# A change to a kernel

A Trainium2 kernel in raw Bass. Each change is traced through the code before it is run; then its result is given, and at the end why.

## The inputs

From the reference program:

~~~python
D_MODEL = 1024
BATCH = 1
SEQ = 256
DEPTH = 2
DEC_BATCH = 1
DEC_SEQ = 256
PAST_LEN = 128
HEAD_DIM = 64
N_Q_HEADS = 8
N_KV_HEADS = 2
Q_PER_KV = N_Q_HEADS // N_KV_HEADS
ATTN_WIDTH = N_Q_HEADS * HEAD_DIM
KV_WIDTH = N_KV_HEADS * HEAD_DIM
WINDOW = 128
ATTN_BLOCK = 128
KEY_SPAN = ATTN_BLOCK + 2 * WINDOW
ROPE_THETA = 10000.0
SSD_HEADS = 16
SSD_HEAD_DIM = 64
SSD_WIDTH = SSD_HEADS * SSD_HEAD_DIM
SSD_GROUPS = 2
SSD_HEADS_PER_GROUP = SSD_HEADS // SSD_GROUPS
SSD_STATE = 128
SSD_CONV = 5
SSD_CHUNK = 128
XBC_WIDTH = SSD_WIDTH + 2 * SSD_GROUPS * SSD_STATE
MIX_WIDTH = ATTN_WIDTH + SSD_WIDTH
IN_PROJ_WIDTH = ATTN_WIDTH + 2 * KV_WIDTH + SSD_WIDTH + XBC_WIDTH + 2 * SSD_HEADS
D_FF = 2816
FFN_CONV = 3
DEEPNORM_ALPHA = (2 * DEPTH) ** 0.25
DEEPNORM_BETA = (8 * DEPTH) ** -0.25
EPS = 1e-5
MASK_VALUE = -1e30
kernel_name = "hymba_style_bidir_ssd_swa_encoder"
_drawn_inputs = setup_inputs
def setup_inputs(seed: int = 0) -> dict:
    key = jax.random.key(seed)
    ks = jax.random.split(key, 24)
    f32 = jnp.float32
    nrm = lambda k, shape: jax.random.normal(k, shape, dtype=f32)
    dt0 = jnp.exp(jax.random.uniform(ks[9], (DEPTH, 2, SSD_HEADS), dtype=f32,
                                     minval=math.log(1e-3), maxval=math.log(1e-1)))
    return {
        "x_prompt": nrm(ks[0], (BATCH, SEQ, D_MODEL)),
        "x_sample": nrm(ks[1], (DEC_BATCH, DEC_SEQ, D_MODEL)),
        "ln_in_g": 1.0 + 0.02 * nrm(ks[2], (D_MODEL,)),
        "ln_in_b": 0.02 * nrm(ks[3], (D_MODEL,)),
        "w_in": nrm(ks[4], (DEPTH, D_MODEL, IN_PROJ_WIDTH)) * D_MODEL ** -0.5,
        "attn_sink": 0.5 * nrm(ks[5], (DEPTH, N_Q_HEADS)),
        "ssd_conv_w": nrm(ks[6], (DEPTH, SSD_CONV, XBC_WIDTH)) * SSD_CONV ** -0.5,
        "ssd_conv_b": 0.02 * nrm(ks[7], (DEPTH, XBC_WIDTH)),
        "ssd_a_log": jnp.log(jax.random.uniform(ks[8], (DEPTH, 2, SSD_HEADS), dtype=f32, minval=1.0, maxval=16.0)),
        "ssd_dt_bias": dt0 + jnp.log(-jnp.expm1(-dt0)),
        "ssd_d": 1.0 + 0.02 * nrm(ks[10], (DEPTH, SSD_HEADS)),
        "ssd_norm_g": 1.0 + 0.02 * nrm(ks[11], (DEPTH, SSD_WIDTH)),
        "w_out": nrm(ks[12], (DEPTH, MIX_WIDTH, D_MODEL)) * (MIX_WIDTH ** -0.5 * DEEPNORM_BETA),
        "ln1_g": 1.0 + 0.02 * nrm(ks[13], (DEPTH, D_MODEL)),
        "ln1_b": 0.02 * nrm(ks[14], (DEPTH, D_MODEL)),
        "w_up": nrm(ks[15], (DEPTH, D_MODEL, 2 * D_FF)) * D_MODEL ** -0.5,
        "ffn_conv_w": nrm(ks[16], (DEPTH, FFN_CONV, D_FF)) * FFN_CONV ** -0.5,
        "ffn_conv_b": 0.02 * nrm(ks[17], (DEPTH, D_FF)),
        "w_down": nrm(ks[18], (DEPTH, D_FF, D_MODEL)) * (D_FF ** -0.5 * DEEPNORM_BETA),
        "ln2_g": 1.0 + 0.02 * nrm(ks[19], (DEPTH, D_MODEL)),
        "ln2_b": 0.02 * nrm(ks[20], (DEPTH, D_MODEL)),
    }
def setup_inputs(seed=0):
    import zlib
    import numpy as np
    out = dict(_drawn_inputs(seed))
    spreads = {}
    factors = {'attn_sink': 8.0,
     'ssd_conv_b': 4.431,
     'ssd_d': 8.0,
     'ssd_norm_g': 6.741,
     'ffn_conv_b': 8.0}
    for name, (base, spread) in spreads.items():
        noise = np.random.default_rng([zlib.crc32(name.encode()), seed]).standard_normal(out[name].shape)
        drawn = base * np.exp(spread * noise) if base else spread * noise
        out[name] = __import__('jax').numpy.asarray(drawn.astype(out[name].dtype))
    for name, factor in factors.items():
        out[name] = (out[name] * factor).astype(out[name].dtype)
    return out
~~~

## The kernel

This version passes the check below. Parts that the changes do not touch are left out, as marked.

~~~python
from contextlib import ExitStack
import numpy as np
import concourse.bass as bass
from concourse import mybir
F32 = mybir.dt.float32
F32R = mybir.dt.float32r
ALU = mybir.AluOpType
ACT = mybir.ActivationFunctionType
AX_X = mybir.AxisListType.X
P = 128
DEPTH, D_MODEL, SEQ, NSEQ = 2, 1024, 256, 2
TOK = NSEQ * SEQ
BLK = 128
NBLK = TOK // BLK
HEAD = 64
QPK = 4
SSD_HEADS, SSD_WIDTH, STATE = 16, 1024, 128
HPG = 8
D_FF = 2816
CT = D_MODEL // P
FT = D_FF // P
ALPHA = (2 * DEPTH) ** 0.25
EPS = 1e-5
MASK = -1e30
SCALE = HEAD ** -0.5
U_DT = 0
U_CONV = 1
N_CONV = 12
U_K, U_V, U_Q = 13, 14, 15
U_Z = 19
U_OUT = 27
N_OUT = 12
U_UP = U_OUT + N_OUT
U_DOWN = U_UP + 2 * FT
UNITS = U_DOWN + FT
RING = 3
assert UNITS % RING == 0 and U_UP % RING == 0
TURNS = UNITS // RING
PM = {}
PF = {}
def _columns(table, widths):
    at = 0
    for name, w in widths:
        table[name] = (at, at + w)
        at += w
    return at
PM_W = _columns(PM, [("conv_w", N_CONV * 5), ("conv_b", N_CONV), ("norm_g", CT), ("sink", 8),
                     ("a_log", 32), ("dt_bias", 32), ("d", SSD_HEADS)])
PF_W = _columns(PF, [("conv_w", FT * 3), ("conv_b", FT), ("ln1_g", CT), ("ln1_b", CT),
                     ("ln2_g", CT), ("ln2_b", CT)])
CN = {}
CN_W = _columns(CN, [("ident", P), ("avg", P), ("upper", P), ("lower", P), ("after", P),
                     ("before", P), ("rot", P), ("cos", SEQ), ("sin", SEQ), ("eps", 1),
                     ("ln_g", CT), ("ln_b", CT)])
SEGS = [(t, g, d) for t in range(NBLK) for g in range(2) for d in range(2)]
ATTN = [(t, g) for t in range(NBLK) for g in range(2)]
SEG_SLOTS = {15: [0], 16: [1], 17: [2, 3], 18: [4], 19: [5, 6], 20: [7], 21: [8, 9], 22: [10],
# ... lines 58 to 77 left out
def mixer_schedule():
    steps = [("G", 0)]
    for n in range(U_OUT + 3):
        if n + 1 < U_OUT:
            steps.append(("G", n + 1))
        if n < U_OUT:
            steps.append(("E", n))
        if U_CONV <= n - 1 < U_CONV + N_CONV:
            steps.append(("SILU", n - 1 - U_CONV))
        if n == 0:
            steps += [("DTT", 0), ("SP", 0)]
        if n == 2:
            steps.append(("SM", 0))
        if n == 6:
            steps += [("CB", 0), ("CB", 1)]
        j = n - 2 - U_CONV
        if j in (0, 1) or 4 <= j < N_CONV:
            steps.append(("T", j))
        if n - 1 == U_V:
            steps.append(("VT", 0))
        if n - 1 == U_K:
            steps.append(("ROT", 4))
        if U_Q <= n - 1 < U_Q + 4:
            steps.append(("ROT", n - 1 - U_Q))
        if 20 <= n - 2 < 28:
            steps.append(("AV", n - 22))
        if n == 14:
            steps.append(("SA", 0))
        for k in SEG_SLOTS.get(n, []):
            steps += seg_steps(k)
        if 20 <= n - 1 < 28:
            steps.append(("AP", n - 21))
        if n == 23:
            steps += [("YT", (t, 0)) for t in range(NBLK - 1)]
        if n == 26:
            steps += [("YT", (3, 0))]
        if n == 27:
            steps += [("YT", (t, 1)) for t in range(NBLK)]
        if 20 <= n < 28:
            steps.append(("AS", n - 20))
        if n < U_OUT:
            steps.append(("S", n + RING))
    steps += [("RS", c) for c in range(CT)]
    steps += [("RMS", 0)]
    for u in range(U_OUT, U_UP):
        steps.append(("G", u))
        if u - U_OUT >= 1:
            steps.append(("RN", u - U_OUT - 1)) if u - U_OUT - 1 < CT else None
        steps.append(("S", u + RING))
    return steps
SCHED = mixer_schedule()
LINKS = 14 + 1 + 5 + 8 + 5 * 8 + 1
def trunk(nc, x_t, units, pm_d, pf_d, cn_d, y_t):
    ctx = ExitStack()
    with ctx:
        def sb(name, shape, dt=F32):
            return ctx.enter_context(nc.sbuf_tensor(name, shape, dt))
        def sem(name):
            return ctx.enter_context(nc.semaphore(name))
        cn = sb("cn", [P, CN_W])
        pm = sb("pm", [P, PM_W])
        pf = sb("pf", [P, PF_W])
# ... lines 140 to 142 left out
        hhi = sb("hhi", [P, CT, TOK], F32R)
        hlo = sb("hlo", [P, CT, TOK], F32R)
# ... lines 145 to 150 left out
        KB = 1024
# ... lines 152 to 155 left out
        def at(name, kb, shape, dtype=F32, start=None):
            return nc.alloc_sbuf_tensor_at(name, shape, dtype, offset=(base if start is None else start) + int(kb * KB))
# ... lines 158 to 171 left out
        ahi = at("ahi", 42, [P, N_OUT, TOK], F32R)
        alo = at("alo", 66, [P, N_OUT, TOK], F32R)
# ... lines 174 to 183 left out
        gcv = at("gcv", 88, [P, TOK])
        gsg = at("gsg", 90, [P, TOK])
        guf = at("guf", 92, [P, TOK])
        ps = ctx.enter_context(nc.psum_tensor("ps", [P, 8, 512], F32))
        def f(view):
            return view.bitcast(F32)
        def cst(name, lo=0, hi=None):
            a, b = CN[name]
            return cn[:, a + lo:(b if hi is None else a + hi)]
        def pmc(name, lo=0, hi=None):
            a, b = PM[name]
            return pm[:, a + lo:(b if hi is None else a + hi)]
        ident = cst("ident")
        cn_loaded, x_loaded = sem("cn_loaded"), sem("x_loaded")
        pm_loaded, pf_loaded = sem("pm_loaded"), sem("pf_loaded")
        raw_loaded = [sem(f"raw_loaded{k}") for k in range(RING)]
        unit_hi, unit_split, unit_used = sem("unit_hi"), sem("unit_split"), sem("unit_used")
# ... lines 201 to 217 left out
        h_rebuilt, acc_done, res_done = sem("h_rebuilt"), sem("acc_done"), sem("res_done")
        ln_mean, ln_cent, ln_sq, ln_sqmm = sem("ln_mean"), sem("ln_cent"), sem("ln_sq"), sem("ln_sqmm")
        ln_rstd = sem("ln_rstd")
        ln_std, ln_scaled, ln_hi, ln_h, h_ready = sem("ln_std"), sem("ln_scaled"), sem("ln_hi"), sem("ln_h"), sem("h_ready")
        glu_center, glu_taps, glu_silu = sem("glu_center"), sem("glu_taps"), sem("glu_silu")
        glu_done, glu_hi, glu_ready = sem("glu_done"), sem("glu_hi"), sem("glu_ready")
        aux_use, y_use = {}, {}
        aux_free, y_free = [], []
        aux_counted, y_counted = {}, {}
        def take(use, free, counted, key, releases, counts=True):
            use[key] = len(free)
            free.append(releases)
            if counts:
                counted[key] = len(counted) + 1
        n_t = 0
        for what, i in SCHED:
# ... lines 234 to 266 left out
        AUX_N, Y_N = len(aux_counted), len(y_counted)
        t_index = {i: n + 1 for n, i in enumerate(i for what, i in SCHED if what == "T")}
        gated_index = {i: n + 1 for n, i in enumerate(i for what, i in SCHED if what == "YT")}
        def aux_bank(key):
            return 6 + aux_use[key] % 2
        def y_bank(key):
            return 4 + y_use[key] % 2
        def wait_aux_free(eng, L, key):
            n = aux_use[key] - 2
            if n >= 0:
                for s, per, count in aux_free[n]:
                    eng.wait_ge(s, L * per + count)
        def wait_y_free(eng, L, key):
            n = y_use[key] - 2
            if n >= 0:
                for s, per, count in y_free[n]:
                    eng.wait_ge(s, L * per + count)
        def wait_aux_full(eng, L, key):
            eng.wait_ge(aux_full, L * AUX_N + aux_counted[key])
        def wait_y_full(eng, L, key):
            eng.wait_ge(y_full, L * Y_N + y_counted[key])
        ACC_ORDER = [4, 5, 6, 7, 0, 1, 2, 3]
        block = ctx.enter_context(nc.Block())
        @block.sync
        def _(sp_eng):
            sp_eng.dma_start(h[:], x_t).then_inc(x_loaded, 16)
            for j in range(RING):
                sp_eng.dma_start(raw[:, j, :], units[j]).then_inc(raw_loaded[j], 16)
            with sp_eng.Fori(1, DEPTH * TURNS) as g:
                for j in range(RING):
                    sp_eng.wait_ge(unit_split, g * RING + (j - RING + 1))
                    sp_eng.dma_start(raw[:, j, :], units[g * RING + j]).then_inc(raw_loaded[j], 16)
            for j in range(RING):
                sp_eng.wait_ge(unit_split, (DEPTH * TURNS - 1) * RING + j + 1)
                sp_eng.dma_start(raw[:, j, :], units[j]).then_inc(raw_loaded[j], 16)
            for c in range(CT):
                sp_eng.wait_ge(h_ready, 2 * DEPTH * CT + c + 1)
                sp_eng.dma_start(y_t[:, c, :], h[:, c, :]).then_inc(y_stored, 16)
            sp_eng.wait_ge(y_stored, CT * 16)
        @block.gpsimd
        def _(pool):
            pool.dma_start(cn[:], cn_d).then_inc(cn_loaded, 16)
            with pool.Fori(0, DEPTH) as L:
                pool.wait_ge(h_ready, (L * 2 + 1) * CT)
                pool.dma_start(pm[:], pm_d[L]).then_inc(pm_loaded, 16)
                pool.dma_start(pf[:], pf_d[L]).then_inc(pf_loaded, 16)
                pool.wait_ge(pm_loaded, L * 16 + 16)
                for t in range(NBLK):
                    pool.wait_ge(xd_done, L * 8 + 2 * t + 2)
                    v = xs_tm[:, t, :].rearrange("p (h c) -> p h c", c=HEAD)
                    d_b = pmc("d").unsqueeze(2).broadcast_to((P, SSD_HEADS, HEAD))
                    nc.gpsimd.tensor_tensor(v, v, d_b, ALU.mult).then_inc(yd_done, 1)
                for c in range(CT):
                    pool.wait_ge(sl_done, L * CT + c + 1)
                    nc.gpsimd.tensor_tensor(h[:, c, :], f(hhi[:, c, :]), f(hlo[:, c, :]), ALU.add).then_inc(h_rebuilt, 1)
        @block.scalar
        def _(act):
            A = nc.scalar.activation
            def split_hi(turn, slot, first=False):
                act.wait_ge(raw_loaded[slot], turn * 16 + 16)
                A(whi[:, slot, :], raw[:, slot, :], ACT.Copy).then_inc(unit_hi, 1)
            def split_next(L, n, more=0):
                act.wait_ge(unit_used, L * UNITS + n + 1 + more * RING)
                split_hi(L * TURNS + (n // RING + 1) + more, n % RING)
            def layer_norm(idx, L, gam, bet):
                for c in range(CT):
                    act.wait_ge(ln_cent, idx * CT + c + 1)
                    if c >= 2:
                        act.wait_ge(ln_sqmm, idx * CT + c - 1)
                    A(sq[:, c % 2, :], h[:, c, :], ACT.Square).then_inc(ln_sq, 1)
                act.wait_ge(ln_sqmm, idx * CT + CT)
                A(std[:], ps[:, 5, :], ACT.Sqrt, bias=cst("eps")).then_inc(ln_std, 1)
                for c in range(CT):
                    act.wait_ge(ln_scaled, idx * CT + c + 1)
                    A(hhi[:, c, :], h[:, c, :], ACT.Identity, bias=bet[:, c:c + 1]).then_inc(ln_hi, 1)
                    act.wait_ge(ln_hi, idx * CT + c + 1)
                    A(h[:, c, :], h[:, c, :], ACT.Identity, bias=bet[:, c:c + 1]).then_inc(ln_h, 1)
            act.wait_ge(cn_loaded, 16)
            for j in range(RING):
                split_hi(0, j)
            layer_norm(0, None, cst("ln_g"), cst("ln_b"))
            with act.Fori(0, DEPTH) as L:
                act.wait_ge(pm_loaded, L * 16 + 16)
                for what, i in SCHED:
                    if what == "S":
                        split_next(L, i - RING)
                    elif what == "E" and i == U_DT:
                        act.wait_ge(unit_used, L * UNITS + i + 1)
                        A(zt[0:32, :], ps[0:32, i % 2, :], ACT.Copy).then_inc(dt_copied, 1)
                    elif what == "E" and i < U_K:
                        j = i - U_CONV
                        act.wait_ge(unit_used, L * UNITS + i + 1)
                        if j >= 2:
                            act.wait_ge(silu_done, L * N_CONV + j - 1)
                        A(cv[:, j % 2, :], ps[:, i % 2, :], ACT.Identity, scale=pmc("conv_w", 5 * j + 2, 5 * j + 3),
                          bias=pmc("conv_b", j, j + 1)).then_inc(conv_center, 1)
                    elif what == "E" and i < U_Z:
                        m = i - U_K
                        act.wait_ge(unit_used, L * UNITS + i + 1)
                        dst = zt[:] if i == U_V else qk[:, 4 if i == U_K else i - U_Q, :]
                        A(dst, ps[:, i % 2, :], ACT.Copy).then_inc(proj_copied, 1)
                    elif what == "E":
                        c = i - U_Z
                        act.wait_ge(unit_used, L * UNITS + i + 1)
                        if c >= 1:
                            act.wait_ge(zs_done, L * CT + c)
                        A(zt[:], ps[:, i % 2, :], ACT.Tanh, scale=0.5).then_inc(tanh_done, 1)
                    elif what == "SILU":
                        act.wait_ge(conv_taps, L * 4 * N_CONV + 4 * i + 4)
# ... lines 376 to 406 left out
                    elif what == "AS":
                        t, g = ATTN[i]
                        c = t % 2
                        for m in range(2):
                            wait_aux_full(act, L, ("AS", i, m))
                            if m == 0:
                                wait_aux_full(act, L, ("AP", i - 1, 1) if i else ("T", 11))
                            src = ps[:, aux_bank(("AS", i, m)), :].rearrange("p (j k) -> p j k", k=SEQ)
                            A(sc[:, 2 * m:2 * m + 2, c * P:(c + 1) * P], src[:, :, c * P:(c + 1) * P],
# ... lines 416 to 438 left out
                    elif what == "RMS":
                        act.wait_ge(rms_mm, L * CT + CT)
                        A(std[:], ps[:, aux_bank(("RS", 0)), :], ACT.Sqrt, bias=cst("eps")).then_inc(rms_std, 1)
                    elif what == "RN":
                        act.wait_ge(ssd_normed, L * CT + i + 1)
                        A(ahi[:, QPK + i, :], zs[:, i, :], ACT.Copy).then_inc(sh_done, 1)
                act.wait_ge(pf_loaded, L * 16 + 16)
                a1, b1 = PF["ln1_b"]
                layer_norm(L * 2 + 1, L, None, pf[:, a1:b1])
                def glu(I, p):
                    n = U_UP + 2 * p
                    off = I * 2 * RING
                    act.wait_ge(unit_used, L * UNITS + off + (n + 1))
                    k = (I * RING + p)
                    w0, _ = PF["conv_w"]
                    v0, _ = PF["conv_b"]
                    A(gcv[:], ps[:, 2 * p, :], ACT.Identity, scale=pf[:, bass.ds(k * 3 + (w0 + 1), 1)],
                      bias=pf[:, bass.ds(k + v0, 1)]).then_inc(glu_center, 1)
                    split_next(L, n, I * 2)
                    act.wait_ge(glu_taps, (L * FT + k + 1) * 2)
                    act.wait_ge(glu_done, L * FT + k + RING)
                    A(gsg[:], gcv[:], ACT.Silu).then_inc(glu_silu, 1)
                    split_next(L, n + 1, I * 2)
                    act.wait_ge(glu_done, L * FT + k + RING + 1)
                    A(uhi[:, bass.ds(k, 1), :].rearrange("p a n -> p (a n)"), guf[:], ACT.Copy).then_inc(glu_hi, 1)
                with act.Fori(0, FT // RING) as I:
                    for p in range(RING):
                        glu(I, p)
                glu(FT // RING, 0)
                with act.Fori(0, FT // RING) as I:
                    for j in range(RING):
                        split_next(L, U_DOWN + j, I)
# ... lines 471 to 474 left out
        def _(pe):
            mm = nc.tensor.matmul
            def three(out, slot, cols, xhi, xlo, start, stop):
                mm(out, whi[:, slot, cols], xhi, start=start, stop=False)
                mm(out, whi[:, slot, cols], xlo, start=False, stop=False)
                return mm(out, wlo[:, slot, cols], xhi, start=False, stop=stop)
            def by_columns(slot, bank, norm=None):
                for c in range(CT):
                    if norm is not None:
                        pe.wait_ge(h_ready, norm * CT + c + 1)
                    last = three(ps[:, bank, :], slot, slice(c * P, (c + 1) * P), hhi[:, c, :], hlo[:, c, :],
                                 c == 0, c == CT - 1)
                last.then_inc(unit_used, 1)
            def by_rows(slot, xhi, xlo, start=False, stop=False, before=None):
                order = ACC_ORDER if stop else range(CT)
                for n, c in enumerate(order):
                    if before and c in before:
                        pe.wait_ge(*before[c])
                    last = three(ps[:, c, :], slot, slice(c * P, (c + 1) * P), xhi, xlo, start, stop)
                    if stop and n < CT - 1:
                        last.then_inc(acc_done, 1)
                last.then_inc(unit_used, 1)
            def layer_norm(idx, res_count):
                for c in range(CT):
                    if res_count is not None and c:
                        pe.wait_ge(res_done, res_count + c + 1)
                    ch = ACC_ORDER[c] if res_count is not None else c
                    if res_count is not None and not c:
                        pe.wait_ge(res_done, res_count + 1)
                    last = mm(ps[:, 4, :], cst("avg"), h[:, ch, :], start=(c == 0), stop=(c == CT - 1))
                last.then_inc(ln_mean, 1)
                for c in range(CT):
                    if c == 0 and res_count is not None:
                        pe.wait_ge(res_done, res_count + 2)
                    pe.wait_ge(ln_sq, idx * CT + c + 1)
                    mm(ps[:, 5, :], cst("avg"), sq[:, c % 2, :], start=(c == 0), stop=(c == CT - 1)).then_inc(ln_sqmm, 1)
            pe.wait_ge(cn_loaded, 16)
            pe.wait_ge(x_loaded, 16)
            layer_norm(0, None)
            with pe.Fori(0, DEPTH) as L:
                for what, i in SCHED:
                    if what == "G" and i < U_OUT:
                        if i == 2:
                            pe.wait_ge(dt_copied, L + 1)
                        elif U_CONV <= i - 2 < U_K:
# ... lines 520 to 522 left out
                        elif i - 2 >= U_Z:
                            pe.wait_ge(zs_done, L * CT + i - 2 - U_Z + 1)
                        pe.wait_ge(unit_split, L * UNITS + i + 1)
                        by_columns(i % RING, i % 2, L * 2 if i == 0 else None)
                    elif what == "G":
                        k = i - U_OUT
                        pe.wait_ge(unit_split, L * UNITS + i + 1)
                        before = {}
                        if k == 0:
# ... lines 532 to 535 left out
                            before = {aux_bank(("RS", 0)): (rms_std, L + 1)}
                        if k >= QPK:
                            pe.wait_ge(sl_done, L * CT + k - QPK + 1)
                        by_rows(i % RING, ahi[:, k, :], alo[:, k, :], k == 0, k == N_OUT - 1, before)
                    elif what == "DTT":
                        pe.wait_ge(dt_copied, L + 1)
                        for t in range(NBLK):
# ... lines 543 to 658 left out
                            wait_aux_free(pe, L, (what, i))
                        mm(ps[:, aux_bank(("RS", 0)), :], cst("avg"), sq[:, i % 2, :], start=(i == 0),
                           stop=(i == CT - 1)).then_inc(rms_mm, 1)
                layer_norm(L * 2 + 1, L * 2 * CT)
                def glu(I, p):
                    k = I * RING + p
                    pe.wait_ge(h_ready, (L * 2 + 2) * CT)
                    pe.wait_ge(glu_done, L * FT + k + 1)
                    for half in range(2):
                        n = U_UP + 2 * p + half
                        pe.wait_ge(unit_split, L * UNITS + I * 2 * RING + (n + 1))
                        by_columns(n % RING, 2 * p + half)
                with pe.Fori(0, FT // RING) as I:
                    for p in range(RING):
                        glu(I, p)
                glu(FT // RING, 0)
                def down(k, n, start=False, stop=False):
                    pe.wait_ge(unit_split, L * UNITS + k + (U_DOWN + 1))
                    pe.wait_ge(glu_ready, L * FT + k + 1)
                    if start:
                        pe.wait_ge(glu_done, L * FT + FT + RING)
                    if isinstance(k, int):
                        xhi, xlo = uhi[:, k, :], ulo[:, k, :]
                    else:
                        xhi = uhi[:, bass.ds(k, 1), :].rearrange("p a n -> p (a n)")
                        xlo = ulo[:, bass.ds(k, 1), :].rearrange("p a n -> p (a n)")
                    by_rows((U_DOWN + n) % RING, xhi, xlo, start, stop)
                down(0, 0, start=True)
                with pe.Fori(0, (FT - 4) // RING) as I:
                    for j in range(RING):
                        down(I * RING + (1 + j), 1 + j)
                for k in range(FT - 3, FT):
                    down(k, k, stop=(k == FT - 1))
                layer_norm(L * 2 + 2, L * 2 * CT + CT)
        @block.vector
        def _(dve):
            V = nc.vector
            def split_lo(slot, count):
                dve.wait_ge(unit_hi, count)
                V.tensor_tensor(wlo[:, slot, :], raw[:, slot, :], f(whi[:, slot, :]), ALU.subtract).then_inc(unit_split, 1)
            def split_next(L, n, more=0):
                split_lo(n % RING, L * UNITS + (n + RING + 1) + more * RING)
            def residual(L, first, acc, rebuilt):
                for n, c in enumerate(ACC_ORDER):
                    if n < CT - 1:
                        dve.wait_ge(acc_done, acc + n + 1)
                    else:
                        dve.wait_ge(unit_used, first)
                    if rebuilt is not None:
                        dve.wait_ge(h_rebuilt, rebuilt + c + 1)
                    V.scalar_tensor_tensor(out=h[:, c, :], in0=h[:, c, :], scalar=ALPHA, in1=ps[:, c, :],
                                           op0=ALU.mult, op1=ALU.add).then_inc(res_done, 1)
            def layer_norm(idx, res_count, gam):
                dve.wait_ge(ln_mean, idx + 1)
                for c in range(CT):
                    V.tensor_tensor(h[:, c, :], h[:, c, :], ps[:, 4, :], ALU.subtract).then_inc(ln_cent, 1)
                dve.wait_ge(ln_std, idx + 1)
                V.reciprocal(std[:], std[:]).then_inc(ln_rstd, 1)
                dve.wait_ge(ln_rstd, idx + 1)
                for c in range(CT):
                    V.scalar_tensor_tensor(out=h[:, c, :], in0=h[:, c, :], scalar=gam[:, c:c + 1], in1=std[:],
                                           op0=ALU.mult, op1=ALU.mult).then_inc(ln_scaled, 1)
                    if c >= 1:
                        low(idx, c - 1)
                low(idx, CT - 1)
            def low(idx, c):
                dve.wait_ge(ln_h, idx * CT + c + 1)
                V.tensor_tensor(hlo[:, c, :], h[:, c, :], f(hhi[:, c, :]), ALU.subtract).then_inc(h_ready, 1)
            dve.sem_inc(glu_done, RING)
            dve.wait_ge(cn_loaded, 16)
            for j in range(RING):
                split_lo(j, j + 1)
            dve.wait_ge(x_loaded, 16)
            layer_norm(0, None, cst("ln_g"))
            with dve.Fori(0, DEPTH) as L:
                count = [0]
                def chain(ins):
                    count[0] += 1
                    ins.then_inc(link, 1)
                    dve.wait_ge(link, L * LINKS + count[0])
                dve.wait_ge(pm_loaded, L * 16 + 16)
                for what, i in SCHED:
                    if what == "S":
                        split_next(L, i - RING)
                    elif what == "E" and U_CONV <= i < U_K:
# ... lines 744 to 747 left out
                        for n, tap in enumerate((0, 1, 3, 4)):
# ... lines 749 to 752 left out
                            V.scalar_tensor_tensor(out=dst[:, :, lo:hi], in0=src[:, :, lo + s:hi + s],
                                                   scalar=pmc("conv_w", 5 * j + tap, 5 * j + tap + 1),
                                                   in1=dst[:, :, lo:hi], op0=ALU.mult, op1=ALU.add).then_inc(conv_taps, 1)
                    elif what == "E" and i >= U_Z:
                        c = i - U_Z
                        dve.wait_ge(tanh_done, L * CT + c + 1)
                        V.scalar_tensor_tensor(out=zs[:, c, :], in0=zt[:], scalar=1.0, in1=ps[:, i % 2, :],
                                               op0=ALU.add, op1=ALU.mult).then_inc(zs_done, 1)
                    elif what == "SP":
                        X, AB, E_, DEN, U1, U2, PL, MX = (sp[:, n, :] for n in range(8))
# ... lines 763 to 866 left out
                    elif what == "AS":
# ... lines 868 to 884 left out
                        chain(V.tensor_scalar(ast[:, 1, :], ast[:, 0, :], -1.0, None, ALU.mult))
                        V.tensor_tensor(ast[:, 2, :], sink, ast[:, 0, :], ALU.subtract).then_inc(as_max, 1)
                        dve.wait_ge(as_exp, L * 8 + i + 1)
                        chain(V.tensor_tensor(ast[:, 5, :], ast[:, 3, :], ast[:, 4, :], ALU.add))
# ... lines 889 to 897 left out
                    elif what == "AV":
# ... lines 899 to 901 left out
                        V.tensor_tensor(alo[rows, 0:QPK, t * BLK:(t + 1) * BLK],
                                        ps[rows, aux_bank((what, i)), :].rearrange("p (j q) -> p j q", q=BLK),
                                        f(ahi[rows, 0:QPK, t * BLK:(t + 1) * BLK]), ALU.subtract).then_inc(al_done, 1)
                    elif what == "RMS":
                        dve.wait_ge(rms_std, L + 1)
# ... lines 907 to 909 left out
                    elif what == "RN":
# ... lines 911 to 914 left out
                        dve.wait_ge(sh_done, L * CT + i + 1)
                        V.tensor_tensor(alo[:, QPK + i, :], zs[:, i, :], f(ahi[:, QPK + i, :]), ALU.subtract).then_inc(sl_done, 1)
                assert count[0] == LINKS, count[0]
                residual(L, L * UNITS + U_UP, L * 14, L * CT)
                dve.wait_ge(pf_loaded, L * 16 + 16)
                a1, b1 = PF["ln1_g"]
                layer_norm(L * 2 + 1, None, pf[:, a1:b1])
                def glu(I, p):
                    n = U_UP + 2 * p
                    k = I * RING + p
                    w0, _ = PF["conv_w"]
                    dst = gcv[:].rearrange("p (b s) -> p b s", b=NSEQ)
                    src = ps[:, 2 * p, :].rearrange("p (b s) -> p b s", b=NSEQ)
                    dve.wait_ge(glu_center, L * FT + k + 1)
                    V.scalar_tensor_tensor(out=dst[:, :, 1:SEQ], in0=src[:, :, 0:SEQ - 1], scalar=pf[:, bass.ds(k * 3 + w0, 1)],
                                           in1=dst[:, :, 1:SEQ], op0=ALU.mult, op1=ALU.add).then_inc(glu_taps, 1)
                    dve.wait_ge(glu_taps, (L * FT + k) * 2 + 1)
                    V.scalar_tensor_tensor(out=dst[:, :, 0:SEQ - 1], in0=src[:, :, 1:SEQ], scalar=pf[:, bass.ds(k * 3 + (w0 + 2), 1)],
                                           in1=dst[:, :, 0:SEQ - 1], op0=ALU.mult, op1=ALU.add).then_inc(glu_taps, 1)
                    split_next(L, n, I * 2)
                    dve.wait_ge(unit_used, L * UNITS + I * 2 * RING + (n + 2))
                    dve.wait_ge(glu_silu, L * FT + k + 1)
                    V.tensor_tensor(guf[:], gsg[:], ps[:, 2 * p + 1, :], ALU.mult).then_inc(glu_done, 1)
                    split_next(L, n + 1, I * 2)
                    dve.wait_ge(glu_hi, L * FT + k + 1)
                    V.tensor_tensor(ulo[:, bass.ds(k, 1), :].rearrange("p a n -> p (a n)"), guf[:],
                                    f(uhi[:, bass.ds(k, 1), :]).rearrange("p a n -> p (a n)"),
                                    ALU.subtract).then_inc(glu_ready, 1)
                with dve.Fori(0, FT // RING) as I:
                    for p in range(RING):
                        glu(I, p)
                glu(FT // RING, 0)
                with dve.Fori(0, FT // RING) as I:
                    for j in range(RING):
                        split_next(L, U_DOWN + j, I)
                split_next(L, UNITS - 1)
                residual(L, L * UNITS + UNITS, L * 14 + 7, None)
                a2, b2 = PF["ln2_g"]
                layer_norm(L * 2 + 2, None, pf[:, a2:b2])
def constants():
    k = np.arange(P)[:, None]
    q = np.arange(P)[None, :]
    rot = np.zeros((P, P), np.float32)
    for m in range(P):
        if m % HEAD < HEAD // 2:
            rot[m + HEAD // 2, m] = -1.0
        else:
            rot[m - HEAD // 2, m] = 1.0
    freq = np.float32(10000.0) ** (-np.arange(0, HEAD, 2, dtype=np.float32) / np.float32(HEAD))
    ang = np.arange(SEQ, dtype=np.float32)[None, :] * freq[np.arange(P) % (HEAD // 2)][:, None]
    return {
        "ident": np.eye(P), "avg": np.full((P, P), 1.0 / D_MODEL), "upper": q >= k, "lower": q <= k,
        "after": k > q, "before": k < q, "rot": rot, "cos": np.cos(ang), "sin": np.sin(ang),
        "eps": np.full((P, 1), EPS),
    }
def lay_out(x_prompt, x_sample, ln_in_g, ln_in_b, w_in, attn_sink, ssd_conv_w, ssd_conv_b, ssd_a_log,
            ssd_dt_bias, ssd_d, ssd_norm_g, w_out, ln1_g, ln1_b, w_up, ffn_conv_w, ffn_conv_b, w_down,
            ln2_g, ln2_b):
    def by_columns(w):
        n = w.shape[1] // P
        return w.reshape(CT, P, n, P).transpose(2, 1, 0, 3).reshape(n, P, D_MODEL)
    def channels(v):
        return v.reshape(-1, P).T
    def everywhere(v):
        return np.broadcast_to(v.reshape(1, -1), (P, v.size))
# ... lines 980 to 1015 left out
def kernel(**inputs):
# ... lines 1017 to 1020 left out
    for name, a in lay_out(**{k: np.asarray(v) for k, v in inputs.items()}).items():
        a = np.ascontiguousarray(a)
        arrays[f"in_{name}"] = a
        args.append(nc.dram_tensor(f"in_{name}", a.shape, mybir.dt.from_np(a.dtype), kind="ExternalInput").ap())
    y_t = nc.dram_tensor("out_y", (P, CT, TOK), F32, kind="ExternalOutput").ap()
# ... lines 1026 to 1030 left out
~~~

## The check

Each version is built for the chip and then run in the instruction-level simulator with its race detector on. The run must end, and the outputs must be finite and agree with the reference within bounds. A version can fail by a data race, a semaphore race, a deadlock, NaN or inf, wrong values, a read of memory that it has not written, or a refusal by the build. The simulator fills memory that was never written with NaN and refuses most reads of bytes that still belong to an earlier tile.

## Change 1, to the kernel above

~~~diff
--- before.py
+++ after.py
@@ -123,7 +123,8 @@
         steps.append(("G", u))
         if u - U_OUT >= 1:
             steps.append(("RN", u - U_OUT - 1)) if u - U_OUT - 1 < CT else None
-        steps.append(("S", u + RING))
+        if u + 1 < U_UP:
+            steps.append(("S", u + RING))
     return steps
 SCHED = mixer_schedule()
 LINKS = 14 + 1 + 5 + 8 + 5 * 8 + 1
@@ -218,7 +219,8 @@
         h_rebuilt, acc_done, res_done = sem("h_rebuilt"), sem("acc_done"), sem("res_done")
         ln_mean, ln_cent, ln_sq, ln_sqmm = sem("ln_mean"), sem("ln_cent"), sem("ln_sq"), sem("ln_sqmm")
         ln_rstd = sem("ln_rstd")
-        ln_std, ln_scaled, ln_hi, ln_h, h_ready = sem("ln_std"), sem("ln_scaled"), sem("ln_hi"), sem("ln_h"), sem("h_ready")
+        ln_std, ln_scaled, ln_hi, h_ready = sem("ln_std"), sem("ln_scaled"), sem("ln_hi"), sem("h_ready")
+        h_back, y_ready = sem("h_back"), sem("y_ready")
         glu_center, glu_taps, glu_silu = sem("glu_center"), sem("glu_taps"), sem("glu_silu")
         glu_done, glu_hi, glu_ready = sem("glu_done"), sem("glu_hi"), sem("glu_ready")
         aux_use, y_use = {}, {}
@@ -286,6 +288,7 @@
         def wait_y_full(eng, L, key):
             eng.wait_ge(y_full, L * Y_N + y_counted[key])
         ACC_ORDER = [4, 5, 6, 7, 0, 1, 2, 3]
+        LAG = 3
         block = ctx.enter_context(nc.Block())
         @block.sync
         def _(sp_eng):
@@ -300,12 +303,19 @@
                 sp_eng.wait_ge(unit_split, (DEPTH * TURNS - 1) * RING + j + 1)
                 sp_eng.dma_start(raw[:, j, :], units[j]).then_inc(raw_loaded[j], 16)
             for c in range(CT):
-                sp_eng.wait_ge(h_ready, 2 * DEPTH * CT + c + 1)
+                sp_eng.wait_ge(y_ready, c + 1)
                 sp_eng.dma_start(y_t[:, c, :], h[:, c, :]).then_inc(y_stored, 16)
             sp_eng.wait_ge(y_stored, CT * 16)
         @block.gpsimd
         def _(pool):
+            def low(idx, bet):
+                for c in range(CT):
+                    pool.wait_ge(ln_hi, idx * CT + c + 1)
+                    nc.gpsimd.scalar_tensor_tensor(out=hlo[:, c, :], in0=h[:, c, :], scalar=bet[:, c:c + 1],
+                                                   in1=f(hhi[:, c, :]), op0=ALU.add, op1=ALU.subtract).then_inc(h_ready, 1)
             pool.dma_start(cn[:], cn_d).then_inc(cn_loaded, 16)
+            pool.wait_ge(cn_loaded, 16)
+            low(0, cst("ln_b"))
             with pool.Fori(0, DEPTH) as L:
                 pool.wait_ge(h_ready, (L * 2 + 1) * CT)
                 pool.dma_start(pm[:], pm_d[L]).then_inc(pm_loaded, 16)
@@ -319,6 +329,14 @@
                 for c in range(CT):
                     pool.wait_ge(sl_done, L * CT + c + 1)
                     nc.gpsimd.tensor_tensor(h[:, c, :], f(hhi[:, c, :]), f(hlo[:, c, :]), ALU.add).then_inc(h_rebuilt, 1)
+                pool.wait_ge(pf_loaded, L * 16 + 16)
+                a1, b1 = PF["ln1_b"]
+                low(L * 2 + 1, pf[:, a1:b1])
+                for c in range(CT):
+                    pool.wait_ge(h_ready, (L * 2 + 1) * CT + c + 1)
+                    nc.gpsimd.tensor_tensor(h[:, c, :], f(hhi[:, c, :]), f(hlo[:, c, :]), ALU.add).then_inc(h_back, 1)
+                a2, b2 = PF["ln2_b"]
+                low(L * 2 + 2, pf[:, a2:b2])
         @block.scalar
         def _(act):
             A = nc.scalar.activation
@@ -339,8 +357,6 @@
                 for c in range(CT):
                     act.wait_ge(ln_scaled, idx * CT + c + 1)
                     A(hhi[:, c, :], h[:, c, :], ACT.Identity, bias=bet[:, c:c + 1]).then_inc(ln_hi, 1)
-                    act.wait_ge(ln_hi, idx * CT + c + 1)
-                    A(h[:, c, :], h[:, c, :], ACT.Identity, bias=bet[:, c:c + 1]).then_inc(ln_h, 1)
             act.wait_ge(cn_loaded, 16)
             for j in range(RING):
                 split_hi(0, j)
@@ -442,17 +458,18 @@
                     elif what == "RN":
                         act.wait_ge(ssd_normed, L * CT + i + 1)
                         A(ahi[:, QPK + i, :], zs[:, i, :], ACT.Copy).then_inc(sh_done, 1)
+                split_next(L, U_UP - 1)
                 act.wait_ge(pf_loaded, L * 16 + 16)
                 a1, b1 = PF["ln1_b"]
                 layer_norm(L * 2 + 1, L, None, pf[:, a1:b1])
                 def glu(I, p):
-                    n = U_UP + 2 * p
+                    n, bank = U_UP + 2 * p, 2 * (p % RING)
                     off = I * 2 * RING
                     act.wait_ge(unit_used, L * UNITS + off + (n + 1))
                     k = (I * RING + p)
                     w0, _ = PF["conv_w"]
                     v0, _ = PF["conv_b"]
-                    A(gcv[:], ps[:, 2 * p, :], ACT.Identity, scale=pf[:, bass.ds(k * 3 + (w0 + 1), 1)],
+                    A(gcv[:], ps[:, bank, :], ACT.Identity, scale=pf[:, bass.ds(k * 3 + (w0 + 1), 1)],
                       bias=pf[:, bass.ds(k + v0, 1)]).then_inc(glu_center, 1)
                     split_next(L, n, I * 2)
                     act.wait_ge(glu_taps, (L * FT + k + 1) * 2)
@@ -461,10 +478,10 @@
                     split_next(L, n + 1, I * 2)
                     act.wait_ge(glu_done, L * FT + k + RING + 1)
                     A(uhi[:, bass.ds(k, 1), :].rearrange("p a n -> p (a n)"), guf[:], ACT.Copy).then_inc(glu_hi, 1)
+                glu(0, 0)
                 with act.Fori(0, FT // RING) as I:
                     for p in range(RING):
-                        glu(I, p)
-                glu(FT // RING, 0)
+                        glu(I, p + 1)
                 with act.Fori(0, FT // RING) as I:
                     for j in range(RING):
                         split_next(L, U_DOWN + j, I)
@@ -485,7 +502,8 @@
                     last = three(ps[:, bank, :], slot, slice(c * P, (c + 1) * P), hhi[:, c, :], hlo[:, c, :],
                                  c == 0, c == CT - 1)
                 last.then_inc(unit_used, 1)
-            def by_rows(slot, xhi, xlo, start=False, stop=False, before=None):
+            def by_rows(slot, xhi, xlo, start=False, residuals=None, before=None):
+                stop = residuals is not None
                 order = ACC_ORDER if stop else range(CT)
                 for n, c in enumerate(order):
                     if before and c in before:
@@ -493,24 +511,28 @@
                     last = three(ps[:, c, :], slot, slice(c * P, (c + 1) * P), xhi, xlo, start, stop)
                     if stop and n < CT - 1:
                         last.then_inc(acc_done, 1)
-                last.then_inc(unit_used, 1)
-            def layer_norm(idx, res_count):
+                    elif n == CT - 1:
+                        last.then_inc(unit_used, 1)
+                    if stop and n >= LAG:
+                        mean(n - LAG, residuals)
+                if stop:
+                    for n in range(CT - LAG, CT):
+                        mean(n, residuals)
+            def mean(n, res_count):
+                if res_count is not None:
+                    pe.wait_ge(res_done, res_count + n + 1)
+                last = mm(ps[:, 4, :], cst("avg"), h[:, ACC_ORDER[n], :], start=(n == 0), stop=(n == CT - 1))
+                if n == CT - 1:
+                    last.then_inc(ln_mean, 1)
+            def squares(idx):
                 for c in range(CT):
-                    if res_count is not None and c:
-                        pe.wait_ge(res_done, res_count + c + 1)
-                    ch = ACC_ORDER[c] if res_count is not None else c
-                    if res_count is not None and not c:
-                        pe.wait_ge(res_done, res_count + 1)
-                    last = mm(ps[:, 4, :], cst("avg"), h[:, ch, :], start=(c == 0), stop=(c == CT - 1))
-                last.then_inc(ln_mean, 1)
-                for c in range(CT):
-                    if c == 0 and res_count is not None:
-                        pe.wait_ge(res_done, res_count + 2)
                     pe.wait_ge(ln_sq, idx * CT + c + 1)
                     mm(ps[:, 5, :], cst("avg"), sq[:, c % 2, :], start=(c == 0), stop=(c == CT - 1)).then_inc(ln_sqmm, 1)
             pe.wait_ge(cn_loaded, 16)
             pe.wait_ge(x_loaded, 16)
-            layer_norm(0, None)
+            for n in range(CT):
+                mean(n, None)
+            squares(0)
             with pe.Fori(0, DEPTH) as L:
                 for what, i in SCHED:
                     if what == "G" and i < U_OUT:
@@ -536,7 +558,7 @@
                             before = {aux_bank(("RS", 0)): (rms_std, L + 1)}
                         if k >= QPK:
                             pe.wait_ge(sl_done, L * CT + k - QPK + 1)
-                        by_rows(i % RING, ahi[:, k, :], alo[:, k, :], k == 0, k == N_OUT - 1, before)
+                        by_rows(i % RING, ahi[:, k, :], alo[:, k, :], k == 0, L * 2 * CT if k == N_OUT - 1 else None, before)
                     elif what == "DTT":
                         pe.wait_ge(dt_copied, L + 1)
                         for t in range(NBLK):
@@ -659,20 +681,19 @@
                             wait_aux_free(pe, L, (what, i))
                         mm(ps[:, aux_bank(("RS", 0)), :], cst("avg"), sq[:, i % 2, :], start=(i == 0),
                            stop=(i == CT - 1)).then_inc(rms_mm, 1)
-                layer_norm(L * 2 + 1, L * 2 * CT)
-                def glu(I, p):
+                squares(L * 2 + 1)
+                def glu(I, p, norm=None):
                     k = I * RING + p
-                    pe.wait_ge(h_ready, (L * 2 + 2) * CT)
                     pe.wait_ge(glu_done, L * FT + k + 1)
                     for half in range(2):
                         n = U_UP + 2 * p + half
                         pe.wait_ge(unit_split, L * UNITS + I * 2 * RING + (n + 1))
-                        by_columns(n % RING, 2 * p + half)
+                        by_columns(n % RING, 2 * (p % RING) + half, norm if half == 0 else None)
+                glu(0, 0, L * 2 + 1)
                 with pe.Fori(0, FT // RING) as I:
                     for p in range(RING):
-                        glu(I, p)
-                glu(FT // RING, 0)
-                def down(k, n, start=False, stop=False):
+                        glu(I, p + 1)
+                def down(k, n, start=False, residuals=None):
                     pe.wait_ge(unit_split, L * UNITS + k + (U_DOWN + 1))
                     pe.wait_ge(glu_ready, L * FT + k + 1)
                     if start:
@@ -682,14 +703,14 @@
                     else:
                         xhi = uhi[:, bass.ds(k, 1), :].rearrange("p a n -> p (a n)")
                         xlo = ulo[:, bass.ds(k, 1), :].rearrange("p a n -> p (a n)")
-                    by_rows((U_DOWN + n) % RING, xhi, xlo, start, stop)
+                    by_rows((U_DOWN + n) % RING, xhi, xlo, start, residuals)
                 down(0, 0, start=True)
                 with pe.Fori(0, (FT - 4) // RING) as I:
                     for j in range(RING):
                         down(I * RING + (1 + j), 1 + j)
                 for k in range(FT - 3, FT):
-                    down(k, k, stop=(k == FT - 1))
-                layer_norm(L * 2 + 2, L * 2 * CT + CT)
+                    down(k, k, residuals=L * 2 * CT + CT if k == FT - 1 else None)
+                squares(L * 2 + 2)
         @block.vector
         def _(dve):
             V = nc.vector
@@ -704,11 +725,10 @@
                         dve.wait_ge(acc_done, acc + n + 1)
                     else:
                         dve.wait_ge(unit_used, first)
-                    if rebuilt is not None:
-                        dve.wait_ge(h_rebuilt, rebuilt + c + 1)
+                    dve.wait_ge(rebuilt, L * CT + c + 1)
                     V.scalar_tensor_tensor(out=h[:, c, :], in0=h[:, c, :], scalar=ALPHA, in1=ps[:, c, :],
                                            op0=ALU.mult, op1=ALU.add).then_inc(res_done, 1)
-            def layer_norm(idx, res_count, gam):
+            def layer_norm(idx, gam):
                 dve.wait_ge(ln_mean, idx + 1)
                 for c in range(CT):
                     V.tensor_tensor(h[:, c, :], h[:, c, :], ps[:, 4, :], ALU.subtract).then_inc(ln_cent, 1)
@@ -718,18 +738,12 @@
                 for c in range(CT):
                     V.scalar_tensor_tensor(out=h[:, c, :], in0=h[:, c, :], scalar=gam[:, c:c + 1], in1=std[:],
                                            op0=ALU.mult, op1=ALU.mult).then_inc(ln_scaled, 1)
-                    if c >= 1:
-                        low(idx, c - 1)
-                low(idx, CT - 1)
-            def low(idx, c):
-                dve.wait_ge(ln_h, idx * CT + c + 1)
-                V.tensor_tensor(hlo[:, c, :], h[:, c, :], f(hhi[:, c, :]), ALU.subtract).then_inc(h_ready, 1)
             dve.sem_inc(glu_done, RING)
             dve.wait_ge(cn_loaded, 16)
             for j in range(RING):
                 split_lo(j, j + 1)
             dve.wait_ge(x_loaded, 16)
-            layer_norm(0, None, cst("ln_g"))
+            layer_norm(0, cst("ln_g"))
             with dve.Fori(0, DEPTH) as L:
                 count = [0]
                 def chain(ins):
@@ -915,16 +929,17 @@
                         dve.wait_ge(sh_done, L * CT + i + 1)
                         V.tensor_tensor(alo[:, QPK + i, :], zs[:, i, :], f(ahi[:, QPK + i, :]), ALU.subtract).then_inc(sl_done, 1)
                 assert count[0] == LINKS, count[0]
-                residual(L, L * UNITS + U_UP, L * 14, L * CT)
+                residual(L, L * UNITS + U_UP, L * 14, h_rebuilt)
+                split_next(L, U_UP - 1)
                 dve.wait_ge(pf_loaded, L * 16 + 16)
                 a1, b1 = PF["ln1_g"]
-                layer_norm(L * 2 + 1, None, pf[:, a1:b1])
+                layer_norm(L * 2 + 1, pf[:, a1:b1])
                 def glu(I, p):
-                    n = U_UP + 2 * p
+                    n, bank = U_UP + 2 * p, 2 * (p % RING)
                     k = I * RING + p
                     w0, _ = PF["conv_w"]
                     dst = gcv[:].rearrange("p (b s) -> p b s", b=NSEQ)
-                    src = ps[:, 2 * p, :].rearrange("p (b s) -> p b s", b=NSEQ)
+                    src = ps[:, bank, :].rearrange("p (b s) -> p b s", b=NSEQ)
                     dve.wait_ge(glu_center, L * FT + k + 1)
                     V.scalar_tensor_tensor(out=dst[:, :, 1:SEQ], in0=src[:, :, 0:SEQ - 1], scalar=pf[:, bass.ds(k * 3 + w0, 1)],
                                            in1=dst[:, :, 1:SEQ], op0=ALU.mult, op1=ALU.add).then_inc(glu_taps, 1)
@@ -934,23 +949,26 @@
                     split_next(L, n, I * 2)
                     dve.wait_ge(unit_used, L * UNITS + I * 2 * RING + (n + 2))
                     dve.wait_ge(glu_silu, L * FT + k + 1)
-                    V.tensor_tensor(guf[:], gsg[:], ps[:, 2 * p + 1, :], ALU.mult).then_inc(glu_done, 1)
+                    V.tensor_tensor(guf[:], gsg[:], ps[:, bank + 1, :], ALU.mult).then_inc(glu_done, 1)
                     split_next(L, n + 1, I * 2)
                     dve.wait_ge(glu_hi, L * FT + k + 1)
                     V.tensor_tensor(ulo[:, bass.ds(k, 1), :].rearrange("p a n -> p (a n)"), guf[:],
                                     f(uhi[:, bass.ds(k, 1), :]).rearrange("p a n -> p (a n)"),
                                     ALU.subtract).then_inc(glu_ready, 1)
+                glu(0, 0)
                 with dve.Fori(0, FT // RING) as I:
                     for p in range(RING):
-                        glu(I, p)
-                glu(FT // RING, 0)
+                        glu(I, p + 1)
                 with dve.Fori(0, FT // RING) as I:
                     for j in range(RING):
                         split_next(L, U_DOWN + j, I)
+                residual(L, L * UNITS + UNITS, L * 14 + 7, h_back)
                 split_next(L, UNITS - 1)
-                residual(L, L * UNITS + UNITS, L * 14 + 7, None)
                 a2, b2 = PF["ln2_g"]
-                layer_norm(L * 2 + 2, None, pf[:, a2:b2])
+                layer_norm(L * 2 + 2, pf[:, a2:b2])
+            for c in range(CT):
+                dve.wait_ge(h_ready, 2 * DEPTH * CT + c + 1)
+                V.tensor_tensor(h[:, c, :], f(hhi[:, c, :]), f(hlo[:, c, :]), ALU.add).then_inc(y_ready, 1)
 def constants():
     k = np.arange(P)[:, None]
     q = np.arange(P)[None, :]
~~~

### Trace

1. The hunks in order.
 - Schedule: the last `("S", u + RING)` (u=38) leaves SCHED.
 - Semaphores: `ln_h` goes; `h_back` and `y_ready` come; `LAG = 3`.
 - Sync: the stores wait on `y_ready`.
 - Pool: `low` writes `hlo` and increments `h_ready`; a second rebuild of `h` increments `h_back`.
 - Scalar: the in-place bias on `h` goes; `split_next(L, U_UP - 1)` follows SCHED; glu uses `bank = 2 * (p % RING)` with pair 0 peeled in front.
 - Tensor: `mean` is interleaved into `by_rows`, `squares` is split off, and glu is peeled with a per-column `h_ready` wait.
 - Vector: `low` goes; residual waits `rebuilt`; `split_next` follows each residual; a final rebuild of `h` increments `y_ready`.

2. Pool `low`: is its operand set legal and its data ready? SBUF only: `h` and `bet` in, `f(hhi)` in, `hlo` out, so the no-PSUM rule for GpSimd is kept. The value is (h + beta) - hhi, where hhi is Scalar's rounding of h + beta; the old code subtracted the same number. `pool.wait_ge(ln_hi, idx * CT + c + 1)` follows Scalar's read of `h`, which itself waited on `ln_scaled`, so Vector's write of `h` is ordered. `bet`: `cn_loaded` is waited for idx 0, `pf_loaded` at L*16+16 for the rest. Whether the builder accepts `scalar_tensor_tensor` on this engine with an F32R output is stated by no printed line; the Trainium skill does not say. It remains a small doubt.

3. Old readers of `hlo`: can Pool overwrite it while TensorE reads? `ln_hi` needs `ln_scaled`, which needs `ln_std`, `ln_sqmm` and so PE's `squares`, queued after every projection. The Trainium skill's TensorE page states that matmuls complete in program order, so the earlier reads are over.

4. Who changes `h` now, and does the missing beta reach anything? After the norm `h` lacks beta. Readers before the residuals: the first residual waits `h_rebuilt`, the second `dve.wait_ge(rebuilt, L * CT + c + 1)` on `h_back`. Both rebuild `h` as hhi + hlo. Pool's `h_back` write at column c waits `h_ready` (2L+1)*8+c+1, its own `low` for idx 2L+1: L=0 gives 9..16, L=1 gives 25..32. That also covers Scalar's and Vector's last touches through `ln_hi`. At the end, Vector waits 33..40, idx 4, writes `h` and increments `y_ready` 1..8; sync stores column c after c+1. Every consumer gets the full value.

5. Could Scalar overwrite `hhi` for idx 2L+2 while Pool still rebuilds from it? Scalar needs `ln_scaled`, Vector needs `ln_mean`, PE needs all eight `res_done`, each after `h_back`. Closed. Between Pool instructions, `low` to `h_back` has its explicit wait, as the Trainium skill's GPSIMD page asks for reads across cores.

6. Parameter reload. Pool's DMA into `pm` and `pf` at L=1 waits `h_ready` 24, which is `low(2)` complete; that implies `ln_hi` and `ln_scaled` 24, so Scalar and Vector have finished with `pf`, and Pool's own `bet` reads are complete too.

7. The removed `ln_h` wait also held Vector at the end of a norm. Could Vector or Scalar enter the mixer and write scratch that may share bytes with `h` (the layout is partly left out) before Pool has read it? Both wait `pm_loaded` L*16+16 first, and that DMA is issued only after `h_ready` (2L+1)*8. The door is shut at the layer start, whatever the hidden layout is.

8. The interleaved mean. Last `by_rows`, order 4,5,6,7,0,1,2,3: at n=3 bank 7 finishes, then `mean(0)` waits `res_done` base+1 and starts a group in bank 4. Vector's residual 0 has read bank 4 by then. At n=4 bank 0 finishes and `mean(1)` reads h[5]; at n=7 bank 3 finishes, `unit_used` rises, then `mean(4)`; then `mean(5..7)`. Start flags in bank 4 clear only that bank, and its projection group is already closed. Bases: L*16 and L*16+8; Vector issues 8 per residual, so they agree. `acc_done` still rises 7 per residual, 14 per layer.

9. Does a cycle arise? Residual 0 needs `acc_done` base+1 (issued at n=0) and `h_rebuilt` L*8+5, which needs `sl_done`; PE has already waited `sl_done` L*8+8 before that unit. Vector's last residual needs `unit_used` L*105+39 or L*105+105, raised before `mean(4)`. With the moves, Vector performs no split between the last by_rows and its residual that needs PE past the mean; in the down phase its loop ends on n=103, needing `unit_used` L*105+104 from the previous unit. No cycle appears.

10. Split order. Scalar makes unit 41 (n=38) after SCHED, Vector after the residual, count L*105+42; both keep unit order. The down phase ends with n=104, making L*105+108, the next layer's third unit. PE does not need these until later. Slot 2 for unit 41 is overwritten only after `unit_used` 39.

11. `squares` into bank 5 without the old `res_done + 2` wait: `mean` has waited all eight counts on the same engine, and `ln_sq` follows `ln_cent`.

12. The glu renumbering. Pair 0, then I=0..6 with p=1..3: k=1..21, 22 pairs. At p=3, n = U_UP+6+6I, slot 0, bank 0; unit count L*105+6I+46 for I=0 is unit 45, right for k=3. PE waits `glu_done` L*22+k+1; with the initial 3, k=3 needs 4, so pair 0's banks 0 and 1 are free. Scalar and Vector compute the same bank, and `bank + 1` is the second half.

13. Peeled pair 0 overlaps the norm: PE writes banks 0 and 1, and the norm's banks are 4 and 5. No bank is shared. Column c waits `h_ready` (2L+1)*8+c+1, L=0: 9..16. Pair 2 in banks 4 and 5 follows all 16, hence after the std read. Removing the wait per pair loses nothing, since PE has met it in order.

14. Weighing: each semaphore keeps a single incrementing engine (`h_ready` Pool alone, `h_back` Pool, `y_ready` Vector), so no wait can be met by a mixture. The riskiest new access is Pool's late read of `h` in `low`, closed by the `h_ready` wait before the `pm` load and by `h_back` before the residual. What remains is the builder's acceptance of the Pool instruction and the omitted lines. The forecast is a pass.

Verdict before the run: it passes the check (chance of passing: 83 in 100).

### Result

The version was refused by the build.

~~~text
ValueError: I-148: Engine Pool is invalid for TensorScalarPtr instruction. Must be DVE. A scalar_tensor_tensor runs only on the Vector engine (DVE), and the compiler refuses the program. Use nc.vector.scalar_tensor_tensor
  line 1044, in kernel: trunk(nc, *args, y_t)
  line 309, in trunk: @block.gpsimd
  line 318, in _: low(0, cst("ln_b"))
  line 314, in low: nc.gpsimd.scalar_tensor_tensor(out=hlo[:, c, :], in0=h[:, c, :], scalar=bet[:, c:c + 1],
~~~

## Trying a fix

The build refuses I-148, the `nc.gpsimd.scalar_tensor_tensor`: it is a TensorScalarPtr instruction on Pool, and a `scalar_tensor_tensor` runs only on DVE. Line 314 is that call and line 318 its first use, `low(0, cst("ln_b"))`; 309 and 1044 are only the callers. Step 2 of the trace left this as a small doubt. The change set it off by moving `low` from Vector to Pool and fusing the bias add into it. To keep `low` on Pool, the repair must compute (h + beta) - hhi with instructions that Pool takes. Its other printed compute calls are all `tensor_tensor`, one with a broadcast operand, so two of those serve: add broadcast `bet` into `h`, then subtract `f(hhi)` into `hlo`. The second reads the first's output, so a semaphore goes between. `low` stays on Pool, its one printed misuse.

~~~diff
--- before.py
+++ after.py
@@ -221,5 +221,5 @@
         ln_rstd = sem("ln_rstd")
         ln_std, ln_scaled, ln_hi, h_ready = sem("ln_std"), sem("ln_scaled"), sem("ln_hi"), sem("h_ready")
-        h_back, y_ready = sem("h_back"), sem("y_ready")
+        h_back, y_ready, h_biased = sem("h_back"), sem("y_ready"), sem("h_biased")
         glu_center, glu_taps, glu_silu = sem("glu_center"), sem("glu_taps"), sem("glu_silu")
         glu_done, glu_hi, glu_ready = sem("glu_done"), sem("glu_hi"), sem("glu_ready")
@@ -312,6 +312,8 @@
                 for c in range(CT):
                     pool.wait_ge(ln_hi, idx * CT + c + 1)
-                    nc.gpsimd.scalar_tensor_tensor(out=hlo[:, c, :], in0=h[:, c, :], scalar=bet[:, c:c + 1],
-                                                   in1=f(hhi[:, c, :]), op0=ALU.add, op1=ALU.subtract).then_inc(h_ready, 1)
+                    b_b = bet[:, c:c + 1].broadcast_to((P, TOK))
+                    nc.gpsimd.tensor_tensor(h[:, c, :], h[:, c, :], b_b, ALU.add).then_inc(h_biased, 1)
+                    pool.wait_ge(h_biased, idx * CT + c + 1)
+                    nc.gpsimd.tensor_tensor(hlo[:, c, :], h[:, c, :], f(hhi[:, c, :]), ALU.subtract).then_inc(h_ready, 1)
             pool.dma_start(cn[:], cn_d).then_inc(cn_loaded, 16)
             pool.wait_ge(cn_loaded, 16)
~~~

Both calls are `tensor_tensor` on SBUF. The add writes `h` only after `ln_hi`, when Scalar has read that column; later writers wait for `h_ready`, `h_rebuilt` or `h_back`. `h_biased` rises eight times a norm, matching idx * CT + c + 1. The risks are the two-dimensional broadcast, the F32R output on Pool, the extra semaphore and a fault in the rest of the change that the refusal hid. The recounted waits favour a pass. Chance of passing: 80 in 100.

The patched version passed the check.

The run confirms that the build accepts both Pool instructions and that the check passes; the patched version was not run on a chip. The patch cures the fault for the check, with `low` kept on Pool. It gives up the single fused pass: each column takes two instructions with a wait between them, and `h` carries the bias again. No run tested the `h_biased` wait alone.

## Why change 1 failed

The engine alone decides here: the compiler admits this form on Vector and nowhere else, whatever its operands, waits and arithmetic. The rule is the build's own, stated in its message. Before the change the same subtraction was a plain `V.tensor_tensor` on Vector, and the bias reached `h` through Scalar's `ACT.Identity`, so Pool held no `scalar_tensor_tensor`.

On a chip. The build refuses this version, so no program exists and nothing reaches a chip.

The trace in hindsight. Step 2 met the deciding line and let it go: it checked the memory and the readiness of the operands, then left the engine's acceptance as "a small doubt". Step 14 named that acceptance among what remained and still forecast a pass.

The first kernel gave a strong hint: every `scalar_tensor_tensor` printed there is issued through `V = nc.vector`, while Pool's printed compute instructions are all `nc.gpsimd.tensor_tensor`.

The patched version bore out the waits recounted in steps 3 to 7 as far as the check can tell, with one difference: `h` no longer lacks the bias after `low`.

To carry over. When a change moves work to another engine, check each moved instruction form against what that engine is shown to run; a `scalar_tensor_tensor` belongs on Vector, and the build refuses it on Pool.
